# A change to a kernel

A Trainium2 kernel in Tile for eight cores. Each change is traced through the code before it is run; then its result is given, and at the end why.

## The inputs

From the reference program:

~~~python
D_MODEL = 1024
BATCH = 1
SEQ = 512
DEPTH = 2
HEAD_DIM = 64
ROPE_THETA = 10000.0
LN_EPS = 1e-5
A_HEADS = 8
MOBA_BLOCK = 256
MOBA_TOPK = 3
MOBA_Q_CHUNK = 32
B_HEADS = 8
B_KV_HEADS = 2
SWA_WINDOW = 128
C_HEADS = 8
C_NOPE_DIM = 64
C_ROPE_DIM = 32
C_V_DIM = 64
C_KV_LATENT = 128
IDX_HEADS = 8
IDX_DIM = 32
DSA_TOPK = 256
DSA_Q_CHUNK = 128
D_HEADS = 8
SB_Q_BLOCK = 128
MIX_WIDTH = A_HEADS * HEAD_DIM + B_HEADS * HEAD_DIM
EVEN_SIZES = (A_HEADS * HEAD_DIM, A_HEADS * HEAD_DIM, A_HEADS * HEAD_DIM,
              B_HEADS * HEAD_DIM, B_KV_HEADS * HEAD_DIM, B_KV_HEADS * HEAD_DIM, MIX_WIDTH)
ODD_SIZES = (C_HEADS * C_NOPE_DIM, C_HEADS * C_ROPE_DIM, C_KV_LATENT, C_ROPE_DIM,
             IDX_HEADS * IDX_DIM, IDX_DIM, IDX_HEADS,
             D_HEADS * HEAD_DIM, D_HEADS * HEAD_DIM, D_HEADS * HEAD_DIM, MIX_WIDTH)
EVEN_IN = sum(EVEN_SIZES)
ODD_IN = sum(ODD_SIZES)
DEEPNORM_ALPHA = (2 * DEPTH) ** 0.25
DEEPNORM_BETA = (8 * DEPTH) ** -0.25
def setup_float32(seed: int = 0) -> dict:
    key = jax.random.key(0)
    ks = jax.random.split(key, 13)
    n_even = (DEPTH + 1) // 2
    n_odd = DEPTH // 2
    def nrm(k, shape, s):
        return jax.random.normal(k, shape, jnp.float32) * s
    return {
        'x': nrm(ks[0], (BATCH, SEQ, D_MODEL), 1.0),
        'c': nrm(ks[1], (BATCH, D_MODEL), 1.0),
        'w_ada': nrm(ks[2], (DEPTH, D_MODEL, 3 * D_MODEL), 0.1 * D_MODEL ** -0.5),
        'b_ada': nrm(ks[3], (DEPTH, 3 * D_MODEL), 0.01),
        'w_in_even': nrm(ks[4], (n_even, D_MODEL, EVEN_IN), D_MODEL ** -0.5),
        'sink_logits': nrm(ks[5], (n_even, B_HEADS), 1.0),
        'w_in_odd': nrm(ks[6], (n_odd, D_MODEL, ODD_IN), D_MODEL ** -0.5),
        'kv_norm_g': 1.0 + nrm(ks[7], (n_odd, C_KV_LATENT), 0.02),
        'w_uk': nrm(ks[8], (n_odd, C_HEADS, C_KV_LATENT, C_NOPE_DIM), C_KV_LATENT ** -0.5),
        'w_uv': nrm(ks[9], (n_odd, C_HEADS, C_KV_LATENT, C_V_DIM), C_KV_LATENT ** -0.5),
        'w_out': nrm(ks[10], (DEPTH, MIX_WIDTH, D_MODEL), MIX_WIDTH ** -0.5 * DEEPNORM_BETA),
        'ln_g': 1.0 + nrm(ks[11], (DEPTH, D_MODEL), 0.02),
        'ln_b': nrm(ks[12], (DEPTH, D_MODEL), 0.02),
    }
def setup_float32(seed=0):
    import zlib
    import numpy as np
    out = dict(_drawn_inputs(seed))
    spreads = {}
    factors = {'b_ada': 8.0, 'sink_logits': 8.0, 'kv_norm_g': 8.0, 'w_uk': 2.813}
    for name, (base, spread) in spreads.items():
        noise = np.random.default_rng([zlib.crc32(name.encode()), seed]).standard_normal(out[name].shape)
        drawn = base * np.exp(spread * noise) if base else spread * noise
        out[name] = __import__('jax').numpy.asarray(drawn.astype(out[name].dtype))
    for name, factor in factors.items():
        out[name] = (out[name] * factor).astype(out[name].dtype)
    return out
def setup_inputs():
    return {k: jnp.asarray(v).astype(jnp.bfloat16) for k, v in setup_float32(0).items()}
~~~

## The kernel

This version passes the check below. Parts that the changes do not touch are left out, as marked.

~~~python
import ml_dtypes
import numpy as np
import concourse.bass as bass
from concourse import mybir
ACT = mybir.ActivationFunctionType
ALU = mybir.AluOpType
AX = mybir.AxisListType
BF = mybir.dt.bfloat16
FH = mybir.dt.float16
F32 = mybir.dt.float32
CORES = ("core_a", "core_b", "hbm")
ALPHA = 4.0 ** 0.25
EPS = 1e-5
BIG = 1e9
def input_shard_spec():
    return {
        "w_ada": (None, None, CORES),
        "b_ada": (None, CORES),
        "sink_logits": (None, CORES),
    }
def _tables():
    t = {}
# ... lines 23 to 44 left out
    sb = np.where(q >= k, -BIG, 0.0)
# ... lines 46 to 52 left out
    for u in range(4):
        for h in range(8):
            m2[:, u * 8 + h] = (p // 64 + 2 * u == h)
    negsel = np.where(q % 32 == k % 32, -BIG, 0.0)
    t["c1"] = np.concatenate([swap32, sb, negtri, sel, negsel, m2, blk2, blk4], 1)
    cm = []
    for r in range(8):
        cm.append(np.where(pos[None, :] > (32 * r + 256 * (p % 64 // 32) + p % 32)[:, None], -30.0, 0.0))
    t["cm"] = np.concatenate(cm, 0)
    half = p[:, None] // 64
    cols = []
    for i in range(3):
        for c in range(2):
            cols.append(5.0 ** -(i + 1) * (1 + 2 * half + c))
    cols.append(1.0 + half)
    cols.append(np.tile(np.arange(1, 9), (128, 1)))
    t["ks"] = np.concatenate(cols, 1)
    f32 = ("ks", "own32")
    f16 = ("rope64",)
    return {n: a.astype(np.float32 if n in f32 else np.float16 if n in f16 else ml_dtypes.bfloat16) for n, a in t.items()}
def kernel(tc, ins, outs):
    nc = tc.nc
    RG = [list(range(8))]
    tb = {n: nc.inline_tensor(np.ascontiguousarray(a), name="tb_" + n) for n, a in _tables().items()}
    pid = nc.sync.partition_id()
    V, S, T, P = nc.vector, nc.scalar, nc.tensor, nc.gpsimd
    SYNC = mybir.DependencyInfo(mybir.DependencyClass.Sync, mybir.DependencyReason.DATA)
    with (
        tc.sbuf_pool(name="k", bufs=1) as kp,
        tc.sbuf_pool(name="w", bufs=2) as wp,
        tc.psum_pool(name="pm", bufs=4) as pm,
        tc.psum_pool(name="pt", bufs=2) as pt,
        tc.psum_pool(name="po", bufs=1) as po,
        tc.psum_pool(name="pd", bufs=1) as pd,
    ):
        S.preload_act_table_set("natural_log_exp_and_others")
        gates = []
        def dma(out, in_):
            d = nc.sync.dma_start(out=out, in_=in_)
            for g in gates:
                tc.add_manual_dep(d.ins, g.ins.name, SYNC, reason="order of the loads")
            return d
        def gate_loads(*insts):
            gates[:] = list(insts)
        def sb(shape, dt, name, tag=None):
            return kp.tile(shape, dt, name=name, tag=tag or name)
        recv0 = sb([128, 8, 3], F32, "recv0")
        recv0b = sb([128, 8, 3], F32, "recv0b")
        oR0 = sb([128, 8, 64], FH, "oR0")
        hR = [sb([128, 4, 2, 8, 32], FH, "hR%d" % i) for i in range(2)]
        ikR = sb([128, 2, 2, 8, 32], FH, "ikR")
        shR = sb([128, 2, 2, 8, 32], FH, "shR")
        oR1 = sb([64, 8, 64], FH, "oR1")
        yR = [sb([128, 8, 256], BF, "yR%d" % i) for i in range(2)]
        cc_cm = tc.collective(replica_groups=RG, shared_outs=[t[:] for t in (recv0, recv0b, oR0, hR[0], hR[1], ikR, shR, oR1, yR[0], yR[1])], sems=10)
        cc = cc_cm.__enter__()
        def bcast(out, in_, sem, **kw):
            inc = cc.remote_dma_broadcast_einops(out, in_, remote_sem=cc.sems[sem], **kw)
            cc.wait_inc(cc.sems[sem], inc, acquire=[out])
        rows0 = sb([16, 128], BF, "rows0")
        dma(out=rows0[0:8, :], in_=ins["c"][0].rearrange("(k p) -> k p", p=128))
        dma(out=rows0[8:14, :], in_=ins["b_ada"].rearrange("l (j p) -> (l j) p", p=128))
        identt = sb([128, 128], BF, "ident")
        dma(out=identt[:], in_=tb["ident"][:])
        ident = identt[:]
        wadat = sb([128, 2, 8, 384], BF, "wadat", "wada")
        wada = [wadat[:, l] for l in range(2)]
        wav = ins["w_ada"].rearrange("l (k p) d -> l p k d", p=128)
        for i in range(2):
            dma(out=wada[0][:, 4 * i:4 * i + 4, :], in_=wav[0][:, 4 * i:4 * i + 4, :])
        xs = sb([128, 4, 1024], BF, "xs", "xs")
        xv = ins["x"][0].rearrange("(t p) d -> p t d", p=128)
        for hf in range(2):
            dma(out=xs[:, :, 512 * hf:512 * hf + 512], in_=xv[:, :, 512 * hf:512 * hf + 512])
        ones = sb([128, 512], BF, "ones")
        V.memset(ones[:], 1.0)
        mones = sb([128, 128], BF, "mones")
        P.memset(mones[:], -1.0)
        eps = sb([128, 1], F32, "eps")
        V.memset(eps[:], EPS)
        def warm(rhs, n):
            dmy = pd.tile([128, 512], F32, name="dmy", tag="dmy")
            for _ in range(n):
                T.matmul(dmy[:, 0:rhs.shape[1]], lhsT=ones[0:rhs.shape[0], 0:128], rhs=rhs, start=True, stop=True)
        def fill(bank, rhs, n):
            for _ in range(n):
                T.matmul(bank[:, 0:rhs.shape[1]], lhsT=ones[:, 0:128], rhs=rhs, start=True, stop=True)
        def silu_parts(cl, w, nm, p1=128):
            e = wp.tile([128, w], F32, name="e" + nm, tag="e%d" % w)
            S.activation(e[0:p1, :], cl, ACT.Exp, scale=-1.0)
            S.activation(e[0:p1, :], e[0:p1, :], ACT.Ln, bias=1.0)
            s = wp.tile([128, w], FH, name="s" + nm, tag="s%d" % w)
            S.activation(s[0:p1, :], e[0:p1, :], ACT.Exp, scale=-1.0)
            return s
        E = mybir.EngineType
        man = tc.manual_schedule(engines={E.PE, E.DVE, E.Activation, E.Pool})
        man.__enter__()
        warm(ones[:], 6)
        pr0 = pt.tile([128, 16], BF, name="pr0", tag="t")
        T.transpose(pr0[:, 0:14], rows0[0:14, :], ident[0:14, 0:14])
        r0 = sb([128, 14], F32, "r0")
        V.tensor_copy(r0[:], pr0[:, 0:14])
        cl = sb([128, 8], F32, "clc")
        V.tensor_scalar(cl[:], r0[:, 0:8], -40.0, None, ALU.max)
        sg = silu_parts(cl[:], 8, "c")
        cond = sb([128, 8], FH, "cond")
        V.tensor_tensor(cond[:], r0[:, 0:8], sg[:], ALU.mult)
        def ada_send(l, recv, sem):
            ps = pt.tile([128, 4], F32, name="pada", tag="t")
            for j in range(3):
                for k in range(8):
                    T.matmul(ps[:, j:j + 1], lhsT=wada[l][:, k, 128 * j:128 * j + 128], rhs=cond[:, k:k + 1], start=(k == 0), stop=(k == 7))
            pay = sb([128, 3], F32, "adapay%d" % l)
            last = V.tensor_tensor(pay[:], ps[:, 0:3], r0[:, 8 + 3 * l:11 + 3 * l], ALU.add)
            bcast(recv[:], pay[:], sem, repeat="R p f -> S p R f")
            return last
        def ada_mod(l, recv):
            mod = recv[:].rearrange("p a b -> p (a b)")
            sc1 = sb([128, 8], F32, "sc1_%d" % l)
            V.tensor_scalar(sc1[:], mod[:, 8:16], 1.0, None, ALU.add)
            g1 = sb([128, 8], F32, "g1_%d" % l)
            V.tensor_scalar(g1[:], mod[:, 16:24], 1.0, None, ALU.add)
            return mod[:, 0:8], sc1, g1
        warm(ones[:], 5)
        sent0 = ada_send(0, recv0, 0)
        gate_loads(sent0)
        we = ins["w_in_even"][0].rearrange("(k p) d -> p k d", p=128)
        kvg = nc.sync.snap(pid // 4)
        wq = sb([128, 8, 128], BF, "wq")
        wk = sb([128, 8, 128], BF, "wk")
        wv = sb([128, 8, 128], BF, "wv")
        wg = sb([128, 8, 128], BF, "wg")
        dma(out=wq[:, :, 0:64], in_=we[:, :, bass.ds(pid * 64, 64)])
        dma(out=wq[:, :, 64:128], in_=we[:, :, bass.ds(pid * 64 + 1536, 64)])
        dma(out=wk[:, :, 0:64], in_=we[:, :, bass.ds(pid * 64 + 512, 64)])
        dma(out=wk[:, :, 64:128], in_=we[:, :, bass.ds(kvg * 64 + 2048, 64)])
        c0 = sb([128, 384], BF, "c0")
        dma(out=c0[:], in_=tb["c0"][:])
        rope64 = sb([128, 1024], FH, "rope64")
        dma(out=rope64[:], in_=tb["rope64"][:])
        snk = sb([1, 1], BF, "snk")
        dma(out=snk[:], in_=ins["sink_logits"][:, :])
        dma(out=wg[:, :, 0:64], in_=we[:, :, bass.ds(pid * 64 + 2304, 64)])
        dma(out=wg[:, :, 64:128], in_=we[:, :, bass.ds(pid * 64 + 2816, 64)])
        dma(out=wv[:, :, 0:64], in_=we[:, :, bass.ds(pid * 64 + 1024, 64)])
        dma(out=wv[:, :, 64:128], in_=we[:, :, bass.ds(kvg * 64 + 2176, 64)])
        xo = sb([64, 1024], BF, "xo", "xo")
        for a in range(2):
            dma(out=xo[32 * a:32 * a + 32, :], in_=ins["x"][0][bass.ds(pid * 32 + 256 * a, 32), :])
        rows1 = sb([32, 128], BF, "rows1")
        dma(out=rows1[0:8, :], in_=ins["ln_g"][0].rearrange("(k p) -> k p", p=128))
        dma(out=rows1[8:16, :], in_=ins["ln_b"][0].rearrange("(k p) -> k p", p=128))
        dma(out=rows1[16:17, :], in_=ins["kv_norm_g"][:, :])
        dma(out=wada[1], in_=wav[1])
        wi = ins["w_in_odd"][0].rearrange("(k p) d -> p k d", p=128)
        OQN, OQR, OCKV, OCKR, OIQ, OIK, OIW, ODQ, ODK, ODV, OG = np.cumsum([0, 512, 256, 128, 32, 256, 32, 8, 512, 512, 512]).tolist()
        c1 = sb([128, 678], BF, "c1")
        dma(out=c1[:], in_=tb["c1"][:])
        w_ik1 = sb([128, 8, 32], BF, "w_ik1")
        dma(out=w_ik1[:], in_=wi[:, :, OIK:OIK + 32])
        own32 = sb([128, 128], F32, "own32")
# ... lines 214 to 243 left out
        for kk in range(4):
            px = pm.tile([128, 2, 512], BF, name="px", tag="mm")
# ... lines 246 to 255 left out
        for k in range(8):
            px, u = pxs[k // 2], k % 2
            if k in (1, 4, 6):
                S.activation(hT[:, k, :], px[:, u, :], ACT.Identity, bias=sh0[:, k:k + 1], scale=sc0[:, k:k + 1])
            else:
                V.tensor_scalar(hT[:, k, :], px[:, u, :], sc0[:, k:k + 1], sh0[:, k:k + 1], ALU.mult, ALU.add)
        def proj(w, M, rhs_of, name):
            ps = pm.tile([128, 512], F32, name=name, tag="mm")
            for k in range(8):
                T.matmul(ps[0:M, :], lhsT=w[:, k, 0:M], rhs=rhs_of(k), start=(k == 0), stop=(k == 7))
            return ps
        def rope(out, ps, swap, cos, sin, nm):
            raw = wp.tile([128, 512], FH, name="raw" + nm)
            S.copy(raw[:], ps[:])
            sw = pt.tile([128, 512], F32, name="sw" + nm, tag="t")
            T.matmul(sw[:], lhsT=swap, rhs=raw[:], start=True, stop=True)
            t1 = wp.tile([128, 512], FH, name="t1" + nm)
            V.tensor_tensor(t1[:], raw[:], cos, ALU.mult)
            t2 = wp.tile([128, 512], FH, name="t2" + nm)
            V.tensor_tensor(t2[:], sw[:], sin, ALU.mult)
            V.tensor_tensor(out, t1[:], t2[:], ALU.add)
        def gate_silu(ps, nm, p1=128):
            cl = wp.tile([128, 512], FH, name="cl" + nm, tag="clg")
            V.tensor_scalar(cl[0:p1, :], ps[0:p1, :], -40.0, None, ALU.max)
            s = silu_parts(cl[0:p1, :], 512, nm, p1)
            g = sb([128, 512], FH, "gate" + nm)
            V.tensor_tensor(g[0:p1, :], cl[0:p1, :], s[0:p1, :], ALU.mult)
            return g
# ... lines 284 to 287 left out
        def rope_a(ps):
            raw = wp.tile([128, 512], FH, name="rawa")
            S.copy(raw[:], ps[:])
            return raw
        def rope_b(raw):
            sw = pt.tile([128, 512], F32, name="swa", tag="t")
            T.matmul(sw[:], lhsT=swap64, rhs=raw[:], start=True, stop=True)
            return sw
        ropet = sb([128, 4, 512], FH, "ropet", "zc")
        def rope_c(o, raw, sw, i):
            V.tensor_tensor(ropet[:, i, :], raw[:], cos, ALU.mult)
            V.tensor_tensor(ropet[:, i + 1, :], sw[:], sin, ALU.mult)
            V.tensor_tensor(o, ropet[:, i, :], ropet[:, i + 1, :], ALU.add)
# ... lines 301 to 304 left out
        pk = pm.tile([128, 512], F32, name="pk", tag="mm")
# ... lines 306 to 313 left out
        pg = pd.tile([128, 512], F32, name="pg", tag="dmy")
# ... lines 315 to 319 left out
        clg = wp.tile([128, 512], FH, name="cl0", tag="clg")
        V.tensor_scalar(clg[:], pg[:], -40.0, None, ALU.max)
        eg0 = wp.tile([128, 512], F32, name="eg0", tag="e512")
        S.activation(eg0[:], clg[:], ACT.Exp, scale=-1.0)
        psv = pd.tile([128, 4, 128], F32, name="psv", tag="dmy")
        def psv_mm(t):
            for k in range(8):
                T.matmul(psv[:, t, :], lhsT=hT[:, k, 128 * t:128 * t + 128], rhs=wv[:, k, :], start=(k == 0), stop=(k == 7))
        def gated(oT, src, gate, t, p0, p1):
            return V.tensor_tensor(
                oT[p0:p1, 4 * (t % 2):4 * (t % 2) + 4, t // 2, :],
                src.rearrange("p (s b) -> p s b", b=32),
                gate[p0:p1, 128 * t:128 * t + 128].rearrange("p (s b) -> p s b", b=32),
                ALU.mult,
            )
        A = [dict() for _ in range(4)]
        sm_ = sb([128, 8], F32, "sm_")
        def f_S(t):
# ... lines 338 to 343 left out
            sA = d["sA"] = po.tile([128, 512], F32, name="sA1", tag="o") if t == 1 else pm.tile([128, 512], F32, name="sA", tag="mm")
            T.matmul(sA[:, 0:nA], lhsT=qT[0:64, q0:q0 + 128], rhs=kT[0:64, 0:nA], start=True, stop=False)
            T.matmul(sA[:, q0:nA], lhsT=ident, rhs=caus, start=False, stop=True)
            sB = d["sB"] = pt.tile([128, 512], F32, name="sB1", tag="t") if t == 1 else pm.tile([128, 512], F32, name="sB", tag="mm")
            T.matmul(sB[:, nB:nB + 1], lhsT=ones[0:1, 0:128], rhs=snk8[:], start=True, stop=True)
            T.matmul(sB[:, 0:nB], lhsT=qT[64:128, q0:q0 + 128], rhs=kT[64:128, k0:nA], start=True, stop=False)
            if t > 0:
                T.matmul(sB[:, 0:128], lhsT=ident, rhs=prevm, start=False, stop=False)
            T.matmul(sB[:, nB - 128:nB], lhsT=ident, rhs=caus, start=False, stop=True)
        def f_MX(t):
            d = A[t]
            mx = sb([128, 2], F32, "mx%d" % t)
            nb = d["nb"] = sb([128, 2], F32, "nb%d" % t)
            V.tensor_reduce(mx[:, 0:1], d["sA"][:, 0:d["nA"]], AX.X, ALU.max)
            V.tensor_reduce(mx[:, 1:2], d["sB"][:, 0:d["nB"] + 1], AX.X, ALU.max)
            V.tensor_scalar(nb[:], mx[:], -0.125, None, ALU.mult)
        def f_EX(t):
            d = A[t]
            nA, nB, nb = d["nA"], d["nB"], d["nb"]
            pe = d["pe"] = sb([128, nA + nB + 2], FH, "pe%d" % t)
            sm = sm_[:, 2 * t:2 * t + 2]
            S.activation(pe[:, 0:nA], d["sA"][:, 0:nA], ACT.Exp, bias=nb[:, 0:1], scale=0.125, accum_out=sm[:, 0:1])
            S.activation(pe[:, nA:nA + nB + 1], d["sB"][:, 0:nB + 1], ACT.Exp, bias=nb[:, 1:2], scale=0.125, accum_out=sm[:, 1:2])
        def f_TP(t):
            d = A[t]
            pT = d["pT"] = pt.tile([128, 6, 128], FH, name="pT", tag="t")
            for j in range((d["nA"] + d["nB"]) // 128):
                T.transpose(pT[:, j, :], d["pe"][:, 128 * j:128 * j + 128], identh[:])
        def f_EV(t, act=False):
            d = A[t]
            ja, jb = d["nA"] // 128, (d["nA"] + d["nB"]) // 128
            pTs = d["pTs"] = sb([128, jb, 128], FH, "pTs%d" % t)
            (S.copy if act else V.tensor_copy)(pTs[:], d["pT"][:, 0:jb, :])
            d.update(ja=ja, jb=jb)
        def f_PV(t):
            d = A[t]
            ja, jb = d["ja"], d["jb"]
            oo = d["oo"] = pm.tile([128, 2, 64], F32, name="oo", tag="mm")
            for j in range(ja, jb):
                T.matmul(oo[:, 1, :], lhsT=d["pTs"][:, j, :], rhs=vv[:, d["k0"] // 128 + j - ja, 64:128], start=(j == ja), stop=(j == jb - 1))
            for j in range(ja):
                T.matmul(oo[:, 0, :], lhsT=d["pTs"][:, j, :], rhs=vv[:, j, 0:64], start=(j == 0), stop=(j == ja - 1))
        def f_RN(t):
            d = A[t]
            on = d["on"] = sb([128, 2, 64], FH, "on%d" % t)
            V.tensor_tensor(on[:], d["oo"][:], rc[:, 2 * t:2 * t + 2].unsqueeze(2).to_broadcast([128, 2, 64]), ALU.mult)
        def f_TO(t):
            T.transpose(ot[:, t, :], A[t]["on"][:].rearrange("p a b -> p (a b)"), identh[:])
        def f_GT(t):
            return gated(oT0, ot[:, t, :], gate0, t, 0, 128)
# ... lines 394 to 425 left out
        sg0 = wp.tile([128, 512], FH, name="sg0", tag="s512")
        S.activation(sg0[:], eg0[:], ACT.Exp, scale=-1.0)
        ot = po.tile([128, 4, 128], FH, name="ot", tag="o")
        for t in (3, 2, 1, 0):
# ... lines 430 to 457 left out
        pr1 = pt.tile([128, 32], BF, name="pr1", tag="t")
# ... lines 459 to 461 left out
        pxo = pt.tile([128, 8, 64], BF, name="pxo", tag="t")
# ... lines 463 to 478 left out
        for k in range(8):
            if k % 2 == 0:
                yps = pm.tile([128, 2, 64], F32, name="yps", tag="mm")
# ... lines 482 to 484 left out
        st = pt.tile([128, 2, 64], F32, name="st", tag="t")
        for i in range(4):
            c = slice(2 * i, 2 * i + 2)
            for k in range(2 * i, 2 * i + 2):
                V.scalar_tensor_tensor(z32[:, k, :], ypss[i][:, k % 2, :], g0[:, k:k + 1], ax0[:, k, :], ALU.mult, ALU.add)
            (V.tensor_copy if i == 3 else S.copy)(zz[:, c, 0, :], z32[:, c, :])
            S.activation(zz[:, c, 1, :], z32[:, c, :], ACT.Square, scale=1.0 / 16)
            for k in range(2 * i, 2 * i + 2):
                T.matmul(st[:].rearrange("p a b -> p (a b)"), lhsT=lnones[:], rhs=zz[:, k, :, :].rearrange("p a b -> p (a b)"), start=(k == 0), stop=(k == 7))
        warm(wo0[:, 0, 0:512], 14)
        def rstd_of(out, var):
            S.activation(out, var, ACT.Ln, bias=eps[:])
            S.activation(out, out, ACT.Exp, scale=-0.5)
        sh1, sc1, g1 = ada_mod(1, recv0b)
        A1 = sb([128, 8], F32, "A1")
# ... lines 500 to 522 left out
        for k in range(2, 4):
            S.activation(h32[:, k, :], xn[:, k, :], ACT.Identity, bias=B1[:, k:k + 1], scale=A1[:, k:k + 1])
        V.tensor_tensor(h32[:, c1_], h32[:, c1_], varb, ALU.mult)
        V.tensor_tensor(h32[:, c1_], h32[:, c1_], B1[:, c1_].unsqueeze(2).to_broadcast([128, 4, 64]), ALU.add)
# ... lines 527 to 531 left out
        def hr_send(hf):
            bcast(hR[hf][:], hL[:, 4 * hf:4 * hf + 4, :].rearrange("p k (a b) -> p k a b", a=2), 3 + 5 * hf, repeat="R p k a b -> S p k a R b")
# ... lines 534 to 538 left out
        p1 = pm.tile([128, 64], F32, name="p1", tag="mm")
        p2s = [pm.tile([128, 2, 64], F32, name="p2", tag="mm") for _ in range(2)]
        def proj_half(out, lhs_of, hl):
            for k in range(8):
                T.matmul(out, lhsT=lhs_of(k), rhs=hs[hl][:, k, :], start=(hl == 0 and k == 0), stop=(hl == 1 and k == 7))
        def ro_a(ps, n, nm, dt=F32):
            raw = sb([128, n, 64], dt, "raw" + nm)
            S.copy(raw[:], ps)
            return raw
        def ro_b(raw, n, nm, dt=F32):
            sw = pt.tile([128, n, 64], F32, name="sw" + nm, tag="t")
            T.matmul(sw[:].rearrange("p a b -> p (a b)"), lhsT=(swap32f[:] if dt == F32 else swap32), rhs=raw[:].rearrange("p a b -> p (a b)"), start=True, stop=True)
            return sw
        def ro_c1(raw, n, nm, dt=F32):
            t1 = sb([128, n, 64], dt, "t1" + nm)
            V.tensor_tensor(t1[:], raw[:], own32[:, 0:64].unsqueeze(1).to_broadcast([128, n, 64]), ALU.mult)
            return t1
        def ro_c2(t1, sw, n, nm, dt=F32, out=None):
            t2 = sb([128, n, 64], dt, "t2" + nm)
            V.tensor_tensor(t2[:], sw[:], own32[:, 64:128].unsqueeze(1).to_broadcast([128, n, 64]), ALU.mult)
            V.tensor_tensor(t1[:] if out is None else out, t1[:], t2[:], ALU.add)
        def w_iq_of(u):
            return lambda k: w_iq[:, k, u, :, :].rearrange("p d c -> p (d c)")
# ... lines 562 to 586 left out
        piq = pt.tile([64, 8], F32, name="piq", tag="t")
# ... lines 588 to 593 left out
        p1b = pm.tile([128, 2, 64], F32, name="p1b", tag="mm")
# ... lines 595 to 598 left out
        piw = pt.tile([128, 8], F32, name="piw", tag="t")
        T.matmul(piw[:], lhsT=self_[:], rhs=iws[:], start=True, stop=True)
        pcq = pd.tile([128, 6, 64], F32, name="pcq", tag="dmy")
        def cq_r(u):
            for k in range(8):
                T.matmul(pcq[:, 4 + u, :], lhsT=w_cqr[:, k, 128 * u:128 * u + 128], rhs=hL[:, k, :], start=(k == 0), stop=(k == 7))
        def cq_n(u):
            for k in range(8):
                T.matmul(pcq[:, u, :], lhsT=w_cqn[:, k, 128 * u:128 * u + 128], rhs=hL[:, k, :], start=(k == 0), stop=(k == 7))
        psc = po.tile([128, 512], F32, name="psc", tag="o")
        t2q = sb([128, 4, 64], F32, "t2q")
        iqh = sb([128, 4, 64], FH, "iqh")
        def iq_add(i):
            c = slice(2 * i, 2 * i + 2)
            V.tensor_tensor(t2q[:, c], sqs[i][:], own32[:, 64:128].unsqueeze(1).to_broadcast([128, 2, 64]), ALU.mult)
            V.tensor_tensor(tqs[i][:], tqs[i][:], t2q[:, c], ALU.add)
            V.tensor_copy(iqh[64:128, c], tqs[i][64:128])
            for j in range(2):
                S.copy(bd[32 * j:32 * j + 32, c, j, :], tqs[i][32 * j:32 * j + 32])
        def iq_low(i):
            c = slice(2 * i, 2 * i + 2)
            for j in range(2):
                r_ = slice(64 + 32 * j, 96 + 32 * j)
                V.tensor_tensor(bd[r_, c, j, :], tqs[i][r_], iqh[r_, c], ALU.subtract)
# ... lines 623 to 644 left out
        def flat(ap):
            return ap.rearrange("p a r b -> p (a r b)")
# ... lines 647 to 649 left out
        ckrT = flat(shR[:, 1])
        h1 = [flat(hR[k // 4][:, k % 4]) for k in range(8)]
        rls = []
        rlt = sb([128, 8, 512], FH, "rlt", "hT")
        def sc_qk(u):
            pr = pm.tile([128, 512], F32, name="prel", tag="mm")
            T.matmul(pr[:], lhsT=bd[:, u].rearrange("p h q -> p (h q)"), rhs=ikT, start=True, stop=False)
            T.matmul(pr[:], lhsT=bd[0:64, u].rearrange("p h q -> p (h q)"), rhs=ikT2[0:64, :], start=False, stop=True)
            rl, rl2 = rlt[:, u, :], rlt[:, 4 + u, :]
            S.activation(rl, pr[:], ACT.Relu)
            V.scalar_tensor_tensor(rl2, pr[:], 0.0, rl, ALU.max, ALU.subtract)
            rls.append((rl, rl2))
        def sc_hi(u):
            T.matmul(psc[:], lhsT=ssel[:, 0, u, :], rhs=rls[u][0], start=(u == 0), stop=False)
        def sc_lo(u):
            T.matmul(psc[:], lhsT=ssel[:, 1, u, :], rhs=rls[u][0], start=False, stop=False)
        def sc_l2(u):
            T.matmul(psc[:], lhsT=ssel[:, 0, u, :], rhs=rls[u][1], start=False, stop=(u == 3))
        S.activation(sqc[:], p1b[:, 0, :], ACT.Square)
        S.copy(ckv_raw[:], p1b[:, 0, :])
        rr1 = ro_a(p1b[:, 1:2, :], 1, "r", FH)
        for u in range(4):
            sc_qk(u)
        pms = pt.tile([128, 64], F32, name="pms", tag="t")
        T.matmul(pms[:], lhsT=ones[:, 0:128], rhs=sqc[:], start=True, stop=True)
        sr1 = ro_b(rr1, 1, "r", FH)
        sc_hi(0)
# ... lines 677 to 688 left out
        rs = sb([128, 64], F32, "rs")
        S.activation(rs[:], pms[:], ACT.Ln, bias=eps[:], scale=1.0 / 128)
        S.activation(rs[:], rs[:], ACT.Exp, scale=-0.5)
        tr1 = ro_c1(rr1, 1, "r", FH)
        ro_c2(tr1, sr1, 1, "r", FH, pay[:, 3:4, :])
# ... lines 694 to 711 left out
        def late_loads():
            dma(out=w_gc[:], in_=wi[:, :, OG:OG + 512])
            dma(out=wuv[:], in_=ins["w_uv"][0].rearrange("h c d -> c h d"))
            for hf in (1, 0):
                dma(out=wo1[:, 4 * hf:4 * hf + 4, :], in_=w1v[:, 4 * hf:4 * hf + 4, :])
            for hf in range(2):
                dma(out=lng1[64 * hf:64 * hf + 64, :], in_=ins["ln_g"][1:2, 512 * hf:512 * hf + 512].partition_broadcast(64))
                dma(out=lnb1[64 * hf:64 * hf + 64, :], in_=ins["ln_b"][1:2, 512 * hf:512 * hf + 512].partition_broadcast(64))
        late_loads()
        G = {}
        def pe_pd(k0):
            def f():
                if k0 == 0:
                    G["pd"] = pm.tile([128, 512], F32, name="pd", tag="mm")
                for k in range(k0, k0 + 4):
                    T.matmul(G["pd"][:], lhsT=w_d[:, k, :], rhs=h1[k], start=(k == 0), stop=(k == 7))
            return f
        def po_pd():
            dq = G["dq"] = sb([64, 512], FH, "dq")
            dk = G["dk"] = sb([64, 512], FH, "dk")
            S.activation(dq[:], G["pd"][0:64, :], ACT.Copy, scale=0.125)
            S.copy(dk[:], G["pd"][64:128, :])
        def pe_pg(k0, k1):
            def f():
                if k0 == 0:
                    G["pg"] = pm.tile([128, 512], F32, name="pgd", tag="mm")
                for k in range(k0, k1):
                    T.matmul(G["pg"][:], lhsT=w_gdv[:, k, :], rhs=h1[k], start=(k == 0), stop=(k == 7))
            return f
        def po_gs():
            G["dvT"] = sb([128, 512], FH, "dvT")
            S.copy(G["dvT"][:], G["pg"][:])
        def po_pg():
            gS = G["dvT"]
            cl = G["cl"] = wp.tile([128, 512], FH, name="cl1", tag="clg")
            V.tensor_scalar(cl[0:64, :], gS[0:64, :], -40.0, None, ALU.max)
        def pe_dv():
            pdv = G["pdv"] = pt.tile([128, 4, 64], FH, name="pdv", tag="t")
            for t in range(4):
                T.transpose(pdv[:, t, :], G["dvT"][64:128, 128 * t:128 * t + 128], identh[64:128, 64:128])
        def po_dv():
            dv = G["dv"] = sb([128, 4, 64], FH, "dv")
            S.copy(dv[:], G["pdv"][:])
        def po_g_parts():
            e = G["eg"] = wp.tile([128, 512], F32, name="eg1", tag="e512")
            sg = G["sg"] = wp.tile([128, 512], FH, name="sg1", tag="s512")
            cl = G["cl"][0:64, :]
            S.activation(e[0:64, :], cl, ACT.Exp, scale=-1.0)
            yield
            S.activation(e[0:64, :], e[0:64, :], ACT.Ln, bias=1.0)
            yield
            S.activation(sg[0:64, :], e[0:64, :], ACT.Exp, scale=-1.0)
            yield
        def po_gate():
            s_ = G["sg"]
            gD = G["gD"] = sb([64, 512], FH, "gD")
            P.tensor_tensor(gD[:], G["cl"][0:64, :], s_[0:64, :], ALU.mult)
# ... lines 769 to 771 left out
        def pe_z(i):
            def f():
                q0 = 128 * i
                n = 512 - q0
                pz = G["pz%d" % i] = pm.tile([128, 512], F32, name="pz", tag="mm")
                T.matmul(pz[:, 0:n], lhsT=G["dk"][:, q0:q0 + 128], rhs=G["dq"][:, q0:512], start=True, stop=False)
                T.matmul(pz[:, 0:128], lhsT=ident, rhs=sbm, start=False, stop=True)
            return f
        def po_zc(i):
            q0 = 128 * i
            n = 512 - q0
            V.tensor_scalar(zc[:, i, q0:512], G["pz%d" % i][:, 0:n], 40.0, -3000.0, ALU.min, ALU.max)
        def po_ez(i):
            q0 = 128 * i
            n = 512 - q0
            ez = wp.tile([128, 512], F32, name="ez", tag="ez")
            S.activation(ez[:, 0:n], zc[:, i, q0:512], ACT.Exp)
            return ez
        def po_ln(i, ez):
            q0 = 128 * i
            S.activation(sp[:, i, q0:512], ez[:, 0:512 - q0], ACT.Ln, bias=1.0)
        def po_sp(i):
            q0 = 128 * i
            n = 512 - q0
            ez = wp.tile([128, 512], F32, name="ez", tag="e512")
            S.activation(ez[:, 0:n], zc[:, i, q0:512], ACT.Exp)
            S.activation(sp[:, i, q0:512], ez[:, 0:n], ACT.Ln, bias=1.0)
        def pe_a(i):
            q0 = 128 * i
            n = 512 - q0
            if i == 3 or i == 0:
                G["pa%d" % i] = po.tile([128, 512], F32, name="pa", tag="o")
            elif i == 1:
                G["pa1"] = pd.tile([128, 512], F32, name="pa1", tag="dmy")
            pa = G["pa3"][:, 128:384] if i == 2 else G["pa%d" % i][:, 0:n]
            T.matmul(pa, lhsT=ident, rhs=zc[:, i, q0:512], start=True, stop=False)
            T.matmul(pa, lhsT=negtri, rhs=sp[:, i, q0:512], start=False, stop=(i == 3))
            for i2 in range(i + 1, 4):
                T.matmul(pa[:, 128 * i2 - q0:n], lhsT=mones[:], rhs=sp[:, i2, 128 * i2:512], start=False, stop=(i2 == 3))
        def po_a(i):
            n = {2: 384, 1: 384, 0: 512}[i]
            o = {2: 0, 1: 384, 0: 768}[i]
            S.activation(aT[:, o:o + n], G["pa%d" % (3 if i == 2 else i)][:, 0:n], ACT.Exp)
        def pe_pv():
            pod = G["pod"] = pd.tile([64, 512], F32, name="pod", tag="dmy")
            for i in range(4):
                q0 = 128 * i
                a0 = (768, 384, 128, 0)[i]
                T.matmul(pod[:, q0:512], lhsT=G["dv"][:, i, :], rhs=aT[:, a0:a0 + 512 - q0], start=(i == 0), stop=(i == 3), skip_group_check=True)
        def po_pv():
            oT1 = sb([64, 8, 2, 32], FH, "oT1")
            V.tensor_tensor(oT1[:].rearrange("p s a b -> p a s b"), G["pod"][:].rearrange("p (a s b) -> p a s b", a=2, s=8), G["gD"][:].rearrange("p (a s b) -> p a s b", a=2, s=8), ALU.mult)
            bcast(oR1[:], oT1[:].rearrange("p s a b -> p s (a b)"), 6, rearrange="R p S f -> S p R f")
        def pe_puk():
            pukT = G["pukT"] = pt.tile([128, 4, 128], BF, name="pukT", tag="t")
            for u in range(4):
                T.transpose(pukT[:, u, :], wuk[:, 2 * u:2 * u + 2, :].rearrange("p h d -> p (h d)"), ident)
        def po_puk():
            wukT = G["wukT"] = sb([128, 4, 128], BF, "wukT")
            S.copy(wukT[:], G["pukT"][:])
        def pe_ql():
            G["pql"] = []
            for e in range(2):
                pql = pm.tile([128, 4, 64], F32, name="pql", tag="mm")
                G["pql"].append(pql)
                for u in range(4):
                    T.matmul(pql[:, u, :], lhsT=G["wukT"][64 * e:64 * e + 64, u, :], rhs=qn[64 * e:64 * e + 64, u, :], start=True, stop=True)
        def po_tc():
            G["tc"] = sb([128, 2, 64], FH, "t1c")
            P.tensor_tensor(G["tc"][:], G["rc"][:], own32[:, 0:64].unsqueeze(1).to_broadcast([128, 2, 64]), ALU.mult)
        def po_ql1():
            ql = G["ql"] = sb([128, 2, 8, 32], FH, "ql")
            for e in range(2):
                S.copy(ql[:].rearrange("p a (u e) b -> p a u e b", e=2)[:, :, :, e], G["pql"][e][:].rearrange("p u (a b) -> p a u b", a=2))
        def po_ql2():
            t2 = sb([128, 2, 64], FH, "t2c")
            V.tensor_tensor(t2[:], G["sc"][:], own32[:, 64:128].unsqueeze(1).to_broadcast([128, 2, 64]), ALU.mult)
            rc = sb([128, 2, 64], FH, "rqc")
            P.tensor_tensor(rc[:], G["tc"][:], t2[:], ALU.add)
            bdr = G["bdr"] = sb([128, 2, 2, 4, 32], FH, "bdr")
            for ht in range(2):
                P.tensor_tensor(
                    bdr[:, ht],
                    rc[:, ht, :].rearrange("p (a b) -> p a b", a=2).unsqueeze(2).to_broadcast([128, 2, 4, 32]),
                    blk4.unsqueeze(1).unsqueeze(3).to_broadcast([128, 2, 4, 32]),
                    ALU.mult,
                )
        def pe_kt():
            pkt = G["pkt"] = pt.tile([128, 4, 128], FH, name="pkt", tag="t")
            for j in range(4):
                T.transpose(pkt[:, j, :], ckvT[:, 128 * j:128 * j + 128], identh[:])
        def po_kt():
            ckt = G["ckt"] = sb([128, 4, 128], FH, "ckt")
            S.copy(ckt[:], G["pkt"][:])
        def pe_g(a, b):
            if a == 0:
                G["pgc"] = pd.tile([128, 256], F32, name="pgc", tag="dmy")
            for u in range(a, b):
                for k in range(8):
                    T.matmul(G["pgc"][:, 64 * u:64 * u + 64], lhsT=w_gc[:, k, 128 * u:128 * u + 128], rhs=hL[:, k, :], start=(k == 0), stop=(k == 7))
        def po_g1():
            G["clc"] = sb([128, 256], FH, "clgc")
            V.tensor_scalar(G["clc"][:], G["pgc"][:], -40.0, None, ALU.max)
        def po_gc_parts():
            e = wp.tile([128, 256], F32, name="egc", tag="e256")
            S.activation(e[:], G["clc"][:], ACT.Exp, scale=-1.0)
            yield
            S.activation(e[:], e[:], ACT.Ln, bias=1.0)
            yield
            sg = G["sgc"] = wp.tile([128, 256], FH, name="sgc", tag="s256")
            S.activation(sg[:], e[:], ACT.Exp, scale=-1.0)
            yield
        def po_g2():
            sgc = G["sgc"]
            gC = G["gC"] = sb([128, 4, 64], FH, "gC")
            P.tensor_tensor(gC[:].rearrange("p a b -> p (a b)"), G["clc"][:], sgc[:], ALU.mult)
        def pe_xg(name, src):
            for k in range(8):
                hf = 64 * (k // 4)
                cs = slice(128 * (k % 4), 128 * (k % 4) + 128)
                T.matmul(G[name][hf:hf + 64, cs], lhsT=src[:, k, :], rhs=ident, start=True, stop=True)
        def pe_gr():
            G["pgr"] = pm.tile([128, 512], F32, name="pgr", tag="mm")
            pe_xg("pgr", gbc)
        def po_gr():
            G["gr"] = sb([128, 512], F32, "gr", "rope64")
            S.activation(G["gr"][:], G["pgr"][:], ACT.Identity, bias=1.0)
        def pe_x():
            G["pxr"] = pm.tile([128, 512], F32, name="pxr", tag="mm")
            pe_xg("pxr", x1)
        csc = 96.0 ** -0.5
        tiles = []
        def pe_s(a, ht):
            def f():
                n = 256 * (a + 1)
                ps = pm.tile([128, 512], F32, name="sC", tag="mm")[:, 0:n]
                T.matmul(ps, lhsT=G["ql"][:, a, 4 * ht:4 * ht + 4, :].rearrange("p h b -> p (h b)"), rhs=ckvT[:, 0:n], start=True, stop=False, skip_group_check=True)
                T.matmul(ps, lhsT=G["bdr"][:, ht, a].rearrange("p h b -> p (h b)"), rhs=ckrT[:, 0:n], start=False, stop=False, skip_group_check=True)
                tiles.append(dict(a=a, ht=ht, n=n, ps=ps))
            return f
        mn = sb([128, 1], F32, "mn")
# ... lines 913 to 940 left out
        V.tensor_scalar(thr[:], ks[:, 0:2], lo[:, 0:1], None, ALU.add)
        S.activation(u32[:], u32[:], ACT.Identity, scale=inv)
        P.tensor_tensor(u32[:], u32[:], cm[:], ALU.add)
        dl = sb([128, 1], F32, "dl")
        S.activation(dl[:], lo[:, 0:1], ACT.Abs)
        S.activation(dl[:], dl[:], ACT.Identity, bias=1.0)
        def r0():
            G["sc"] = ro_b(G["rc"], 2, "c", FH)
            pe_pg(5, 8)()
            pe_z(0)()
            pe_z(1)()
        def r1():
            for u in range(4):
                cq_n(u)
            pe_z(2)()
            pe_z(3)()
        def r2():
            fb = pt.tile([128, 512], F32, name="fb", tag="t")
            pe_kt()
            fill(fb, h1[0], 2)
            pe_dv()
            pe_g(0, 2)
            pe_ql()
        def r3():
            pe_g(2, 4)
            pe_s(1, 0)()
            pe_s(0, 0)()
        def r4():
            G["fb"] = pt.tile([128, 512], F32, name="fb", tag="t")
            pe_s(1, 1)()
            pe_s(0, 1)()
            fill(G["fb"], h1[0], 2)
        def d0():
            po_ql2()
            po_gs()
        def d1():
            po_zc(0)
            po_sp(0)
            S.copy(qn[:], pcq[:, 0:4, :])
        def d2():
            po_pg()
            gp = G["gp"] = po_g_parts()
            po_zc(1)
            e1 = po_ez(1)
            po_ql1()
            po_ln(1, e1)
            po_dv()
            po_kt()
        def d3():
            po_zc(2)
            po_zc(3)
            e2, e3 = po_ez(2), po_ez(3)
            po_ln(2, e2)
            po_ln(3, e3)
        def d4():
            po_g1()
        pns = po.tile([128, 8], F32, name="pns", tag="o")
        pes, dvs = (r0, r1, r2, r3, r4), (d0, d1, d2, d3, d4)
        for i in range(5):
            if i < 3:
                for c in range(2):
                    V.tensor_scalar(junk[:], u16[:], thr[:, c:c + 1], None, ALU.is_ge, ALU.add, accum_out=cnt[:, c:c + 1])
                nc_ = 2
            else:
                V.tensor_scalar(junk[:], u32[:], thr[:, 0:1], None, ALU.is_ge, ALU.add, accum_out=cnt[:, 0:1])
                nc_ = 1
            V.tensor_scalar(cge[:, 0:nc_], cnt[:, 0:nc_], 127.5, None, ALU.is_ge)
            pn = pns[:, i:i + 1]
            for c in range(nc_):
                T.matmul(pn, lhsT=sel, rhs=cge[:, c:c + 1], start=(c == 0), stop=(c == nc_ - 1))
            step = 5.0 ** -(i + 1) if i < 3 else wst[:, i - 3:i - 2]
            if i == 1:
                V.tensor_scalar(wst[:, 0:1], dl[:], 2.0 ** -10 / 3, 0.008 / 3, ALU.mult, ALU.add)
                V.tensor_scalar(wst[:, 1:2], wst[:, 0:1], 1.0 / 3, None, ALU.mult)
            if i < 2:
                V.tensor_scalar(pre[:], ks[:, 2 * i + 2:2 * i + 4], lo[:, i:i + 1], None, ALU.add)
            elif i == 2:
                V.scalar_tensor_tensor(lo[:, 2:3], dl[:], -(2.0 ** -11), lo[:, 2:3], ALU.mult, ALU.add)
                V.scalar_tensor_tensor(pre[:, 0:1], ks[:, 6:7], wst[:, 0:1], lo[:, 2:3], ALU.mult, ALU.add)
            elif i == 3:
                V.scalar_tensor_tensor(pre[:, 0:1], ks[:, 6:7], wst[:, 1:2], lo[:, 3:4], ALU.mult, ALU.add)
            else:
                V.tensor_scalar(pre[:, 0:1], lo[:, 4:5], wst[:, 1:2], None, ALU.add)
            w_ = 2 if i < 2 else 1
            pes[i]()
            dvs[i]()
            V.scalar_tensor_tensor(thr[:, 0:w_], pn.to_broadcast([128, w_]), step, pre[:, 0:w_], ALU.mult, ALU.add)
            V.scalar_tensor_tensor(lo[:, i + 1:i + 2], pn, step, lo[:, i:i + 1], ALU.mult, ALU.add)
        nhi = sb([128, 1], F32, "nhi")
        V.tensor_scalar(nhi[:], thr[:, 0:1], -1.0, None, ALU.mult)
        cs_ = sb([128, 1], F32, "cs")
        lo1 = sb([128, 1], F32, "lo1")
        P.tensor_scalar(lo1[:], lo[:, 5:6], 1.0, None, ALU.add)
        junk2 = sb([128, 512], FH, "junk2")
        S.activation(junk2[:], u32[:], ACT.Sign, bias=nhi[:], accum_out=cs_[:])
        rk = sb([128, 1], F32, "rk")
        P.tensor_scalar(rk[:], cs_[:], -0.5, -128.0, ALU.mult, ALU.add)
        w32 = sb([128, 512], F32, "w32")
        V.scalar_tensor_tensor(w32[:], u32[:], thr[:, 0:1], u32[:], ALU.is_lt, ALU.add)
        m8 = sb([128, 8], F32, "m8")
        V.max(out=m8[:], in_=w32[:])
        pe_a(3)
        pe_a(2)
        next(G["gp"])
        po_a(2)
        pe_a(1)
        next(G["gp"])
        po_a(1)
        next(G["gp"])
        po_gate()
        j8 = sb([128, 8], F32, "j8")
        tv = sb([128, 1], F32, "tv")
        V.scalar_tensor_tensor(j8[:], ks[:, 7:15], rk[:], m8[:], ALU.is_equal, ALU.mult, accum_out=tv[:])
        V.tensor_tensor(tv[:], tv[:], lo1[:], ALU.max)
        uns = sb([64, 512], BF, "uns")
        V.tensor_scalar(uns[:], u32[0:64, :], 1.0, tv[0:64, :], ALU.add, ALU.is_lt)
        ckt = G["ckt"]
        def g_mask(d):
            a = d["a"]
            T.matmul(d["ps"], lhsT=negsel[32 * a:32 * a + 32, :], rhs=uns[32 * a:32 * a + 32, 0:d["n"]], start=False, stop=True, skip_group_check=True)
        nbC = sb([128, 4], F32, "nbC")
        smC = sb([128, 4], F32, "smC")
        rcC = sb([128, 4], F32, "rcC")
        mxC = sb([128, 4], F32, "mxC")
        def col(d, t):
            i = 2 * d["a"] + d["ht"]
            return t[:, i:i + 1]
        def g_max(d):
            V.tensor_reduce(col(d, mxC), d["ps"], AX.X, ALU.max)
        def g_nb(d):
            V.tensor_scalar(col(d, nbC), col(d, mxC), -csc, None, ALU.mult)
        def g_exp(d):
            i = 2 * d["a"] + d["ht"]
            d["pe"] = sb([128, 512], FH, "peC%d" % i)
            S.activation(d["pe"][:, 0:d["n"]], d["ps"], ACT.Exp, bias=col(d, nbC), scale=csc, accum_out=col(d, smC))
        def g_rc(d):
            V.reciprocal(col(d, rcC), col(d, smC))
        def g_dg(d):
            d["dg"] = sb([128, 128], FH, "dgC%d" % (2 * d["a"] + d["ht"]), "dgC%d" % d["a"])
            V.tensor_scalar(d["dg"][:], identh[:], col(d, rcC), None, ALU.mult)
        def g_tp(d):
            d["pT"] = pt.tile([128, 4, 128], F32, name="pTC", tag="t")
            for j in range(d["n"] // 128):
                T.matmul(d["pT"][:, j, :], lhsT=d["pe"][:, 128 * j:128 * j + 128], rhs=d["dg"][:], start=True, stop=True)
        def g_ev(d, eng):
            nb_ = d["n"] // 128
            d["pTs"] = sb([128, 4, 128], FH, "pTsC%d" % (2 * d["a"] + d["ht"]), (None, "gate0", None, "dvT")[2 * d["a"] + d["ht"]])
            (S.copy if eng is S else V.tensor_copy)(d["pTs"][:, 0:nb_, :], d["pT"][:, 0:nb_, :])
        def g_pv(d):
            nb_ = d["n"] // 128
            out = pol[:, d["a"], 4 * d["ht"]:4 * d["ht"] + 4, :].rearrange("p h b -> p (h b)")
            for j in range(nb_):
                T.matmul(out, lhsT=ckt[:, j, :], rhs=d["pTs"][:, j, :], start=(j == 0), stop=(j == nb_ - 1))
        t0, t1, t2, t3 = tiles
        pols = []
        def g_pol():
            pols.append(pm.tile([128, 2, 4, 32], F32, name="pol", tag="mm"))
        def g_pv(d):
            nb_ = d["n"] // 128
            out = pols[d["ht"]][:, d["a"]].rearrange("p h b -> p (h b)")
            for j in range(nb_):
                T.matmul(out, lhsT=ckt[:, j, :], rhs=d["pTs"][:, j, :], start=(j == 0), stop=(j == nb_ - 1))
        ol = sb([128, 8, 2, 32], FH, "ol")
        oC = sb([128, 4, 64], FH, "oC")
        def g_ol(ht):
            V.tensor_copy(ol[:, 4 * ht:4 * ht + 4].rearrange("p h a b -> p a h b"), pols[ht][:])
        def g_uv(ht):
            for h in range(4 * ht, 4 * ht + 4):
                p0 = 64 * (h % 2)
                T.matmul(puv[p0:p0 + 64, h // 2, :], lhsT=wuv[:, h, :], rhs=ol[:, h].rearrange("p a b -> p (a b)"), start=True, stop=True)
        def g_oc(ht):
            c = slice(2 * ht, 2 * ht + 2)
            V.tensor_tensor(oC[:, c], puv[:, c], G["gC"][:, c], ALU.mult)
        def g_py(us, lhs, first=False, last=False):
            for hf in range(2):
                for u in us:
                    T.matmul(py[64 * hf:64 * hf + 64, :], lhsT=lhs[:, u % 4, :], rhs=wo1[:, u, 512 * hf:512 * hf + 512], start=(first and u == us[0]), stop=(last and u == us[-1]), skip_group_check=True)
        for d in tiles:
            g_mask(d)
        pe_a(0)
        po_a(0)
        oR1p = sb([128, 4, 64], FH, "oR1p")
        oR1v = oR1[:].rearrange("p (u e) f -> p u e f", e=2)
        fill(G["fb"], h1[0], 2)
        pe_pv()
        fill(G["fb"], h1[0], 3)
        g_max(t0)
        g_max(t1)
        g_nb(t0)
        g_exp(t0)
        g_max(t2)
        g_nb(t1)
        g_exp(t1)
        g_max(t3)
        g_nb(t2)
        g_exp(t2)
        g_nb(t3)
        g_exp(t3)
        g_rc(t0)
        g_rc(t1)
        g_dg(t0)
        g_tp(t0)
        g_dg(t1)
        g_tp(t1)
        po_pv()
        pu = po.tile([128, 512], F32, name="puv", tag="o")
        puv = pu[:, 0:256].rearrange("p (u f) -> p u f", u=4)
        g_ev(t0, S)
        g_ev(t1, S)
        gcp = po_gc_parts()
        next(gcp)
        fill(pu, h1[0], 1)
        g_pol()
        pe_x()
        pe_gr()
        g_rc(t2)
        g_rc(t3)
        g_dg(t2)
        g_tp(t2)
        g_dg(t3)
        g_pv(t0)
        g_tp(t3)
        g_ev(t2, V)
        g_pv(t1)
        S.copy(oR1p[0:64], oR1v[:, :, 0, :])
        P.tensor_copy(oR1p[64:128], oR1v[:, :, 1, :])
        next(gcp)
        g_ev(t3, S)
        next(gcp)
        po_g2()
        po_gr()
        py = pd.tile([128, 512], F32, name="py", tag="dmy")
        g_py((4, 5), oR1p, first=True)
        g_ol(0)
        g_pol()
        g_pv(t2)
        g_pv(t3)
        g_uv(0)
        g_py((6, 7), oR1p)
        g_ol(1)
        g_oc(0)
        g_uv(1)
        g_oc(1)
        g_py((0, 1), oC)
        g_py((2, 3), oC, last=True)
        z1 = sb([128, 512], F32, "z1", "h32")
        s2 = sb([128, 2], F32, "s2")
        sq1_ = sb([128, 512], F32, "sq1", "zz")
        V.tensor_tensor(z1[:], py[:], G["gr"][:], ALU.mult)
        V.scalar_tensor_tensor(z1[:], G["pxr"][:], ALPHA, z1[:], ALU.mult, ALU.add, accum_out=s2[:, 0:1])
        S.activation(sq1_[:], z1[:], ACT.Square, accum_out=s2[:, 1:2])
        pst = pt.tile([128, 2], F32, name="pst", tag="t")
        T.matmul(pst[:], lhsT=pairm[:], rhs=s2[:], start=True, stop=True)
        ms = sb([128, 2], F32, "ms")
        v1 = sb([128, 1], F32, "v1")
        S.activation(v1[:], pst[:, 0:1], ACT.Square, scale=1.0 / 1024)
        V.tensor_scalar(ms[:, 1:2], pst[:, 1:2], 1.0 / 1024, EPS, ALU.mult, ALU.add)
        V.tensor_scalar(ms[:, 0:1], pst[:, 0:1], 1.0 / 1024, None, ALU.mult)
        S.activation(v1[:], v1[:], ACT.Ln, bias=ms[:, 1:2], scale=-1.0)
        S.activation(v1[:], v1[:], ACT.Exp, scale=-0.5)
        V.scalar_tensor_tensor(z1[:], z1[:], ms[:, 0:1], lng1[:], ALU.subtract, ALU.mult)
        yo = sb([128, 512], BF, "yo")
        for i in range(2):
            c = slice(256 * i, 256 * i + 256)
            V.scalar_tensor_tensor(yo[:, c], z1[:, c], v1[:], lnb1[:, c], ALU.mult, ALU.add)
            bcast(yR[i][:], yo[:, c], 7 + 2 * i, repeat="R p f -> S p R f")
        man.__exit__(None, None, None)
        cc_cm.__exit__(None, None, None)
        for i in range(2):
            for hf in range(2):
                for a in range(2):
                    p0 = 64 * hf + 32 * a
                    f0 = 512 * hf + 256 * i
                    nc.sync.dma_start(out=outs[0][0][256 * a:256 * a + 256, f0:f0 + 256].rearrange("(r b) f -> b r f", b=32), in_=yR[i][p0:p0 + 32, :, :])
~~~

## The check

Each version is built for the chip and then run in the instruction-level simulator with its race detector on. The run must end, and the outputs must be finite and agree with the reference within bounds. A version can fail by a data race, a semaphore race, a deadlock, NaN or inf, wrong values, a read of memory that it has not written, or a refusal by the build. The simulator fills memory that was never written with NaN and refuses most reads of bytes that still belong to an earlier tile. Tile gives a tile its slot at its first write; tiles of one tag take their slots in the order in which the code first writes them, while other ready work may be reordered; a deadlock over slots is found when the kernel is built.

## Change 1, to the kernel above

~~~diff
--- before.py
+++ after.py
@@ -130,6 +130,9 @@
         P.memset(mones[:], -1.0)
         eps = sb([128, 1], F32, "eps")
         V.memset(eps[:], EPS)
+        eps2 = sb([128, 2], F32, "eps2")
+        P.memset(eps2[:, 0:1], 0.0)
+        P.memset(eps2[:, 1:2], EPS)
         def warm(rhs, n):
             dmy = pd.tile([128, 512], F32, name="dmy", tag="dmy")
             for _ in range(n):
@@ -1093,6 +1096,7 @@
                 T.matmul(out, lhsT=ckt[:, j, :], rhs=d["pTs"][:, j, :], start=(j == 0), stop=(j == nb_ - 1))
         t0, t1, t2, t3 = tiles
         pols = []
+        puvs = {}
         def g_pol():
             pols.append(pm.tile([128, 2, 4, 32], F32, name="pol", tag="mm"))
         def g_pv(d):
@@ -1105,12 +1109,13 @@
         def g_ol(ht):
             V.tensor_copy(ol[:, 4 * ht:4 * ht + 4].rearrange("p h a b -> p a h b"), pols[ht][:])
         def g_uv(ht):
+            puv = puvs[ht] = puv0 if ht == 0 else pm.tile([128, 4, 64], F32, name="puv1", tag="mm")
             for h in range(4 * ht, 4 * ht + 4):
                 p0 = 64 * (h % 2)
                 T.matmul(puv[p0:p0 + 64, h // 2, :], lhsT=wuv[:, h, :], rhs=ol[:, h].rearrange("p a b -> p (a b)"), start=True, stop=True)
         def g_oc(ht):
             c = slice(2 * ht, 2 * ht + 2)
-            V.tensor_tensor(oC[:, c], puv[:, c], G["gC"][:, c], ALU.mult)
+            V.tensor_tensor(oC[:, c], puvs[ht][:, c], G["gC"][:, c], ALU.mult)
         def g_py(us, lhs, first=False, last=False):
             for hf in range(2):
                 for u in us:
@@ -1118,7 +1123,6 @@
         for d in tiles:
             g_mask(d)
         pe_a(0)
-        po_a(0)
         oR1p = sb([128, 4, 64], FH, "oR1p")
         oR1v = oR1[:].rearrange("p (u e) f -> p u e f", e=2)
         fill(G["fb"], h1[0], 2)
@@ -1128,6 +1132,7 @@
         g_max(t1)
         g_nb(t0)
         g_exp(t0)
+        po_a(0)
         g_max(t2)
         g_nb(t1)
         g_exp(t1)
@@ -1142,9 +1147,11 @@
         g_tp(t0)
         g_dg(t1)
         g_tp(t1)
+        g_rc(t2)
+        g_dg(t2)
         po_pv()
         pu = po.tile([128, 512], F32, name="puv", tag="o")
-        puv = pu[:, 0:256].rearrange("p (u f) -> p u f", u=4)
+        puv0 = pu[:, 0:256].rearrange("p (u f) -> p u f", u=4)
         g_ev(t0, S)
         g_ev(t1, S)
         gcp = po_gc_parts()
@@ -1152,31 +1159,28 @@
         fill(pu, h1[0], 1)
         g_pol()
         pe_x()
+        g_tp(t2)
+        g_rc(t3)
+        g_dg(t3)
         pe_gr()
-        g_rc(t2)
-        g_rc(t3)
-        g_dg(t2)
-        g_tp(t2)
-        g_dg(t3)
         g_pv(t0)
+        g_pv(t1)
         g_tp(t3)
         g_ev(t2, V)
-        g_pv(t1)
+        next(gcp)
         S.copy(oR1p[0:64], oR1v[:, :, 0, :])
         P.tensor_copy(oR1p[64:128], oR1v[:, :, 1, :])
-        next(gcp)
         g_ev(t3, S)
         next(gcp)
         po_g2()
         po_gr()
         py = pd.tile([128, 512], F32, name="py", tag="dmy")
-        g_py((4, 5), oR1p, first=True)
         g_ol(0)
         g_pol()
+        g_uv(0)
         g_pv(t2)
         g_pv(t3)
-        g_uv(0)
-        g_py((6, 7), oR1p)
+        g_py((4, 5, 6, 7), oR1p, first=True)
         g_ol(1)
         g_oc(0)
         g_uv(1)
@@ -1193,9 +1197,8 @@
         T.matmul(pst[:], lhsT=pairm[:], rhs=s2[:], start=True, stop=True)
         ms = sb([128, 2], F32, "ms")
         v1 = sb([128, 1], F32, "v1")
-        S.activation(v1[:], pst[:, 0:1], ACT.Square, scale=1.0 / 1024)
-        V.tensor_scalar(ms[:, 1:2], pst[:, 1:2], 1.0 / 1024, EPS, ALU.mult, ALU.add)
-        V.tensor_scalar(ms[:, 0:1], pst[:, 0:1], 1.0 / 1024, None, ALU.mult)
+        V.scalar_tensor_tensor(ms[:], pst[:], 1.0 / 1024, eps2[:], ALU.mult, ALU.add)
+        S.activation(v1[:], ms[:, 0:1], ACT.Square)
         S.activation(v1[:], v1[:], ACT.Ln, bias=ms[:, 1:2], scale=-1.0)
         S.activation(v1[:], v1[:], ACT.Exp, scale=-0.5)
         V.scalar_tensor_tensor(z1[:], z1[:], ms[:, 0:1], lng1[:], ALU.subtract, ALU.mult)
~~~

### Trace

1. The diff, hunk by hunk.
 - `eps2`: new [128, 2] F32 SBUF tile, two Pool memsets (0.0 and EPS).
 - `puvs = {}`: Python only.
 - `g_uv` and `g_oc`: ht 0 uses `puv0` (tag "o"); ht 1 gets a new PSUM tile `puv1`, tag "mm"; `g_oc` reads `puvs[ht]`.
 - `po_a(0)` is removed after `pe_a(0)`.
 - `po_a(0)` is put back after `g_exp(t0)`.
 - `g_rc(t2)`, `g_dg(t2)` move up before `po_pv()`; `puv` is renamed `puv0`.
 - `g_tp(t2)`, `g_rc(t3)`, `g_dg(t3)` move before `pe_gr()`; `g_pv(t1)` moves before `g_tp(t3)`; a `next(gcp)` moves before the `oR1p` copies; `g_uv(0)` moves before `g_pv(t2)`; the two early `g_py` calls become one over u = 4..7.
 - LayerNorm tail: `ms` comes from one `scalar_tensor_tensor` with `eps2`; `v1` is the Square of `ms[:, 0:1]`.

2. `eps2`. `P.memset(eps2[:, 0:1], 0.0)` and `P.memset(eps2[:, 1:2], EPS)` fill both columns long before the tail. Pool writes SBUF here, not PSUM, and the tile holds 8 bytes a partition. The tail reads `pst[:]` [128, 2] as its only PSUM tensor and `eps2[:]` from SBUF. The Trainium skill's PSUM page allows a VectorE instruction one PSUM tensor input, so the operands are legal. Results: column 0 is pst0/1024 + 0, the mean; column 1 is pst1/1024 + EPS. The Square of the mean equals the old `Square(pst0, scale=1/1024)`. Ln then takes EPS + E[z²] − mean². The values are kept, and the cross-engine dependence on `ms` is tracked by Tile.

3. `puvs`. `g_uv(0)` stores `puvs[0] = puv0` and writes h = 0..3, hence columns h // 2 = 0, 1, both 64-partition halves. `g_oc(0)` reads `c = slice(0, 2)`. `g_uv(1)` writes h = 4..7, columns 2, 3 of `puv1`; `g_oc(1)` reads `slice(2, 4)`. No unwritten column of `puv1` is read. `puv0` is assigned before the first call to `g_uv`, and `fill(pu, h1[0], 1)` precedes it on the PE. The names resolve and the columns match.

4. "mm" slots, four buffers. The four score tiles t0..t3 hold them at the mask. First writes afterwards are pxr, pgr, pol0 (`g_pv(t0)`), pol1 (`g_pv(t2)`), puv1. The score tiles are released by `g_exp(t0)` to `g_exp(t3)`, none of which needs the later tiles, so four slots come free for pxr, pgr, pol0, pol1. For puv1 one further slot is needed: pgr ends at `po_gr()` and pol0 at `g_ol(0)`, both earlier in the streams than `g_uv(1)`; pxr lives until the z1 sum. Allocation from the free pool gives puv1 a freed slot and does not need pxr's. No slot cycle shows.

5. "t" and dg slots. `g_dg(t2)` and `g_dg(t3)` share tag `dgC1` with one buffer. The new order is `g_dg(t2)`, `g_tp(t2)`, `g_dg(t3)`, `g_tp(t3)`: the reader of t2's diagonal is on the PE before anything on the PE waits for t3's. `g_rc(t2)` and `g_rc(t3)` come after `g_exp(t2)` and `g_exp(t3)`, so the sums exist. The third `pTC` waits for `g_ev(t0, S)` and the fourth for `g_ev(t1, S)`, both already earlier on ScalarE. These waits point backwards.

6. gcp. The generator yields after Exp, Ln and Exp. Three `next(gcp)` calls remain: one after `g_ev(t1, S)`, one after `g_ev(t2, V)`, one after `g_ev(t3, S)`. `po_g2` still follows the third, so `G["sgc"]` is set. `g_py((4, 5, 6, 7), ...)` starts at u = 4 with `first`, and `(2, 3)` ends with `last`; `lhs[:, u % 4, :]` is 0..3. Order of accumulation only is affected.

7. The moved `po_a(0)`. Does any reader of its output sit between the old and new places? The new code order is:
 `pe_a(0)`, `oR1p`/`oR1v`, `fill(G["fb"], h1[0], 2)`, `pe_pv()`, `fill(..., 3)`, `g_max(t0)`, `g_max(t1)`, `g_nb(t0)`, `g_exp(t0)`, `po_a(0)`.
 The hunk headers confirm this: the unchanged lines between the two hunks hold `pe_pv()`, the second fill and `g_max(t0)`.

8. What `po_a` writes. With n and o from its dictionaries: `po_a(2)` writes `aT[:, 0:384]`, `po_a(1)` writes `aT[:, 384:768]`, `po_a(0)` writes `aT[:, 768:1280]`. The first two are called earlier, after `pe_a(2)` and `pe_a(1)`.

9. What `pe_pv` reads, with `a0 = (768, 384, 128, 0)[i]` and width 512 − 128i.
 - i = 0: `aT[:, 768:1280]`, width 512.
 - i = 1: `aT[:, 384:768]`, width 384.
 - i = 2: `aT[:, 128:384]`, width 256.
 - i = 3: `aT[:, 0:128]`, width 128.
 Trips 1 to 3 are covered by `po_a(2)` and `po_a(1)`. Trip 0 needs exactly the 512 columns of `po_a(0)`, now traced later.

10. Could dependency tracking still make the PE wait for that Exp? Tile builds RAW and WAR edges from the trace of accesses in code order. At `pe_pv` no printed write of `aT[:, 768:1280]` exists, so there is no RAW edge; the later `po_a(0)` instead gets a WAR edge and is held until the matmul has read. The matmul therefore reads before the write on every schedule, with no race and no cycle. The allocation of `aT` is in lines left out, so its slot's former owner is not visible. Either its upper columns were never written, or they belong to an earlier tile; both are reads of bytes this tile never filled.

11. Consequence. Trip 0 is the first matmul of `pod` with `start=True` over all 512 columns, so bad bytes enter every column, then `oT1`, then the broadcast to `oR1`. If the simulator lets the read pass on NaN fill, NaN follows through `py`; if the bytes belong to an earlier tile, the read is refused.

12. Weighing. Steps 2 to 6 close. Step 10 is certain and comes before any effect in the tail: the first fault is a read of `aT[:, 768:1280]` before its only write. NaN on the way is its second face and the nearest alternative. The forecast is a failure by reading memory not yet written.

Verdict before the run: it reads memory that it has not written, or goes out of bounds (chance of passing: 3 in 100).

### Result

The version read memory that it had not written, or went out of bounds.

~~~text
concourse.bass_interp.WorkerFailure: Worker process crashed during simulation: 1 (exit code 1), 3 (exit code 1), 5 (exit code 1), 6 (exit code 1), 7 (exit code 1), 8 (exit code 1)
Worker 1 raised RuntimeError: Attempt to read data for sbuf tensor aT_1034 (id: 147) accessed memory that's potentially conflicting with
- rlt_958 (line 98, id: 131)
(The other workers' errors are in this exception's `raised`, and on stderr.)
~~~

## Why change 1 failed

Another version passed the same check. Against the failing version:

~~~diff
--- before.py
+++ after.py
@@ -1126,13 +1126,13 @@
         oR1p = sb([128, 4, 64], FH, "oR1p")
         oR1v = oR1[:].rearrange("p (u e) f -> p u e f", e=2)
         fill(G["fb"], h1[0], 2)
-        pe_pv()
-        fill(G["fb"], h1[0], 3)
         g_max(t0)
         g_max(t1)
         g_nb(t0)
         g_exp(t0)
         po_a(0)
+        pe_pv()
+        fill(G["fb"], h1[0], 3)
         g_max(t2)
         g_nb(t1)
         g_exp(t1)
~~~

The change moves `po_a(0)` from directly after `pe_a(0)` to after `g_exp(t0)`, but leaves `pe_pv()` where it was, so `pe_pv()` is now traced first. `po_a(0)` is the printed write of `aT[:, 768:1280]` (o = 768, n = 512). Trip i = 0 of `pe_pv` takes `a0` = 768 and width 512, exactly those columns; `po_a(2)` and `po_a(1)` had filled only 0 to 768.

Tile orders conflicting accesses as the code lists them. With the Exp listed later, the matmul gets no dependence on it, and the Exp waits for the matmul's read instead. So the read meets bytes that the message still credits to `rlt`. The message names the pair `aT` and `rlt`; it names no instruction, but the repair moves only `pe_pv()` and a `fill` that does not read `aT`, and trips 1 to 3 read written columns, which leaves the trip-0 matmul as the reader. How `aT` came to share bytes with `rlt` is in lines left out.

The deciding rule comes from the code order, and the checker refuses most reads of an earlier tile's bytes.

In the passing kernel `po_a(0)` stood before `pe_pv()`. The repair moves `pe_pv()` and its following `fill` below `po_a(0)`: a cure, since the read now depends on the write.

A chip would be harmed as well (not run): by the code, trip 0 of `pod` would take leftover bytes in place of the weights, and `oT1` would carry the result on.

The trace in hindsight. Steps 7 to 10 decided it, and their ranges recount correctly: 0 to 384, 384 to 768 and 768 to 1280 written; 768, 384, 128 and 0 as read starts.

Step 5 is false: "`g_dg(t2)` and `g_dg(t3)` share tag `dgC1`". The tag uses `d["a"]`, and `tiles` is appended as (a, ht) = (1, 0), (0, 0), (1, 1), (0, 1). So t0 and t2 share `dgC1`, t1 and t3 share `dgC0`; `g_tp(t0)` and `g_tp(t1)` are traced before the tags are reused, so no fault follows. Step 6's "Order of accumulation only is affected" is loose: each half of `py` still sums u = 4, 5, 6, 7 in that order, and only the issue order of the matmuls changes.

The result settles step 10's open choice, and step 11's: the bytes belonged to an earlier tile, `rlt`, and the read was refused. The allocation of `aT` rested on left-out lines, as step 10 states.

To carry over. When a change delays a call that fills one part of a shared tile, list every later-traced reader of that column range and check that each still comes after the write: Tile makes no dependence on a write that the code lists after the read.
